# A change to a kernel

A Trainium2 kernel in raw Bass. Each change is traced through the code before it is run; then its result is given, and at the end why.

## The inputs

From the reference program:

~~~python
D_MODEL = 1024
BATCH = 1
SEQ = 1024
DEPTH = 1
MIX_WIDTH = D_MODEL
SGU_WIDTH = MIX_WIDTH // 2
SGU_GROUPS = 8
SGU_GROUP_DIM = SGU_WIDTH // SGU_GROUPS
CHUNK = 128
DIFF_WIDTH = MIX_WIDTH - SGU_WIDTH
DIFF_HEADS = 4
DIFF_HEAD_DIM = DIFF_WIDTH // (2 * DIFF_HEADS)
DIFF_V_DIM = 2 * DIFF_HEAD_DIM
Q_BLOCK = 128
REL_BUCKETS = 32
REL_MAX_DIST = 128
PEER_HEADS = 8
PEER_N_KEYS = 128
PEER_EXPERTS = PEER_N_KEYS * PEER_N_KEYS
PEER_TOPK = 16
PEER_KEY_DIM = 256
PEER_HALF = PEER_KEY_DIM // 2
PEER_TOKEN_BLOCK = 128
IN_COLS = 2 * SGU_WIDTH + 3 * DIFF_WIDTH
N_ADA = 6
EPS = 1e-6
kernel_name = "hybrid_sgu_diffattn_peer_block"
_drawn_inputs = setup_inputs
def setup_inputs(seed: int = 0) -> dict:
    key = jax.random.key(seed)
    ks = jax.random.split(key, 20)
    f32 = jnp.float32
    D = D_MODEL
    nrm = lambda k, shape, s: jax.random.normal(k, shape, f32) * s
    return {
        "x": nrm(ks[0], (BATCH, SEQ, D), 1.0),
        "c": nrm(ks[1], (BATCH, D), 1.0),
        "w_ada": nrm(ks[2], (DEPTH, D, N_ADA * D), 0.5 * D ** -0.5),
        "b_ada": nrm(ks[3], (DEPTH, N_ADA * D), 0.01),
        "norm_g": 1.0 + nrm(ks[4], (DEPTH, 4, D), 0.05),
        "w_in": nrm(ks[5], (DEPTH, D, IN_COLS), D ** -0.5),
        "sgu_ln_g": 1.0 + nrm(ks[6], (DEPTH, SGU_WIDTH), 0.05),
        "sgu_ln_b": nrm(ks[7], (DEPTH, SGU_WIDTH), 0.01),
        "sgu_w": nrm(ks[8], (DEPTH, SGU_GROUPS, CHUNK, CHUNK), CHUNK ** -0.5),
        "sgu_b": 1.0 + nrm(ks[9], (DEPTH, SGU_GROUPS, CHUNK), 0.1),
        "diff_lambda": nrm(ks[10], (DEPTH, 4, DIFF_HEAD_DIM), 0.1),
        "diff_subln_g": 1.0 + nrm(ks[11], (DEPTH, DIFF_V_DIM), 0.05),
        "rel_bias": nrm(ks[12], (REL_BUCKETS, DIFF_HEADS), 0.5),
        "w_out": nrm(ks[13], (DEPTH, MIX_WIDTH, D), MIX_WIDTH ** -0.5),
        "peer_w_query": nrm(ks[14], (DEPTH, D, PEER_HEADS * PEER_KEY_DIM), D ** -0.5),
        "peer_sub_keys": nrm(ks[15], (DEPTH, PEER_HEADS, 2, PEER_N_KEYS, PEER_HALF), PEER_HALF ** -0.5),
        "peer_u": nrm(ks[16], (DEPTH, PEER_EXPERTS, D), D ** -0.5),
        "peer_v": nrm(ks[17], (DEPTH, PEER_EXPERTS, D), D ** -0.5),
    }
def setup_inputs(seed=0):
    import zlib
    import numpy as np
    out = dict(_drawn_inputs(seed))
    spreads = {}
    factors = {'sgu_ln_b': 5.417}
    for name, (base, spread) in spreads.items():
        noise = np.random.default_rng([zlib.crc32(name.encode()), seed]).standard_normal(out[name].shape)
        drawn = base * np.exp(spread * noise) if base else spread * noise
        out[name] = __import__('jax').numpy.asarray(drawn.astype(out[name].dtype))
    for name, factor in factors.items():
        out[name] = (out[name] * factor).astype(out[name].dtype)
    return out
~~~

## The kernel

This version passes the check below. Parts that the changes do not touch are left out, as marked.

~~~python
import math
import concourse.bass as bass
from concourse import mybir
from contextlib import ExitStack
import numpy as np
F32 = mybir.dt.float32
F32R = mybir.dt.float32r
U32 = mybir.dt.uint32
I32 = mybir.dt.int32
ALU = mybir.AluOpType
ACT = mybir.ActivationFunctionType
AX = mybir.AxisListType
P = 128
D = 1024
DC = D // P
S = 1024
TT = S // P
HALF = 512
HEADS = 8
TOPK = 16
NKEY = 128
HC = 2 * HEADS
ETILES = NKEY
NQ = HC
LOWEST = -3.0e38
GT = 8
GBLK = 32
EPS = 1e-6
NG = 3
ND = TT - NG
T0 = NG * P
TD = ND * P
# ... lines 33 to 41 stand in the diff
    def __init__(self, nc, ctx, h_rows, u_rows, v_rows):
        sb = lambda n, s, d=F32: ctx.enter_context(nc.sbuf_tensor(n, s, d, side="right"))
# ... lines 44 to 50 stand in the diff
        self.index_ready = [sem(f"row_index_ready{i}") for i in range(NG)]
        self.fetched = [sem(f"fetched{i}") for i in range(NBUF)]
        self.consumed, self.gelu_done, self.coef_done = sem("row_consumed"), sem("row_gelu"), sem("row_coef")
    @staticmethod
    def step(n):
        return n // (NG * PICKS), n // PICKS % NG, n % PICKS
    def fetch(self, pool, nc, n):
        table, tile, k = self.step(n)
        if table == 0 and k % TOPK == 0:
            pool.wait_ge(self.index_ready[tile], k // TOPK + 1)
        if n >= NBUF:
            pool.wait_ge(self.consumed, n - NBUF + 1)
        rows = (self.u_rows, self.v_rows)[table]
        nc.gpsimd.indirect_dma_start(self.buf[:, n % NBUF], None, rows,
                                     bass.IndirectOffsetOnAxis(ap=self.at[:, tile, k:k + 1], axis=0)).then_inc(self.fetched[n % NBUF], 16)
# ... lines 66 to 72 stand in the diff
            nc.vector.tensor_tensor(self.act[:], self.act[:], self.gate[:], ALU.mult).then_inc(self.coef_done, 1)
            dve.wait_ge(self.coef_done, 1)
        dve.wait_ge(self.fetched[n % NBUF], 16 * (n // NBUF + 1))
        if n:
            dve.wait_ge(self.consumed, n)
        row, pick = self.buf[:, n % NBUF], self.act[:, tile, k:k + 1]
        if table == 0:
# ... lines 80 to 91 stand in the diff
            want = min(want, Rows.U_STEPS - done)
        elif gelu_at is None:
            gelu_at, want = e, 0
        steps.append((done, done + want))
        done += want
    return steps, done, gelu_at
class Chain:
    def __init__(self, eng, sem):
        self.eng, self.sem, self.n = eng, sem, 0
# ... lines 101 to 110 left out
def loop(nc, eng, start, end):
    return nc.Fori(start, end, engines=[eng.engine], hint_back_edge=True)
def route_and_up(nc, h_hi, h_lo, stage, columns, ident, cols, keys_t, v_cols, v_in, a_in, g_raw, g_in, scores, act_d, gate_d, rows):
    with ExitStack() as ctx:
        sb = lambda n, s, d=F32: ctx.enter_context(nc.sbuf_tensor(n, s, d))
        sem = lambda n: ctx.enter_context(nc.semaphore(n))
        raw, c_hi, c_lo = columns.raw, columns.hi, columns.lo
# ... lines 118 to 122 left out
        g_buf = sb("g_buf", [P, ETILES, GBLK])
# ... lines 124 to 137 left out
        pick = sb("pick", [P, 2, TOPK, TOPK])
# ... lines 139 to 163 left out
        dve_step = sem("dve_step")
        last_n = NQ + ETILES - 1
        steps, in_up, gelu_at = row_schedule()
# ... lines 167 to 171 left out
        def _(sp):
# ... lines 173 to 178 left out
            with loop(nc, sp, 0, HEADS) as u:
                load_ahead(2 * u, 0)
                for c in range(2):
                    sp.wait_ge(sc_copied, 2 * u + c + 1)
                    dst = scores[NG:, bass.ds(u, 1), :, c, :].rearrange("a h t n -> t (a h) n")
                    sp.dma_start(dst, sc_out[:, c, NG:]).then_inc(sc_stored[c], 16)
                load_ahead(2 * u + 1, 1)
            for c in range(2):
                sp.wait_ge(sc_stored[c], 16 * HEADS)
            def next_scores(i):
                if i >= 2:
                    sp.wait_ge(head_read, NG * HEADS + i - 1)
                sp.dma_start(sc_in[:, i % 2], heads[NG * HEADS + i]).then_inc(sc_loaded[i % 2], 16)
# ... lines 192 to 196 left out
            for e in range(ETILES):
# ... lines 198 to 204 left out
                if g == GROUPS + 4:
                    sp.wait_ge(g_stored, 16 * (GROUPS // 4))
                    for part in gate_parts(gate_d, 0):
                        sp.dma_start(g_raw[0][:, part[0]].rearrange("p b j t -> p b (j t)"), part[1]).then_inc(g_in[0], 16)
                sp.wait_ge(res_done, e + NQ + 1)
                sp.dma_start(act_d[e], res[:, e % 2, 0:TD]).then_inc(res_out[e % 2], 16)
            sp.wait_ge(lo_done, NQ + ETILES)
            for b in range(2):
                sp.dma_start(stage[:, (2 + b) * D:(3 + b) * D], v_cols[b]).then_inc(v_in[b], 16)
            for b in range(2):
                sp.wait_ge(res_out[b], 16 * ETILES // 2)
# ... lines 216 to 218 left out
        def _(act):
# ... lines 220 to 223 left out
            def queries(u):
# ... lines 225 to 231 left out
                for c in range(2):
                    act.wait_ge(sc_mm, 2 * u + c + 1)
                    act.wait_ge(sc_stored[c], 16 * u)
                    act.wait_ge(head_read, NG * u)
# ... lines 236 to 239 left out
            def gates_copy(g):
                if g == 0:
                    for c in range(2):
                        act.wait_ge(sc_stored[c], 16 * HEADS)
                    act.wait_ge(head_read, NG * HEADS)
# ... lines 245 to 249 left out
            def second_gates(g):
# ... lines 251 to 254 left out
                for half in range(2):
                    if g or half:
                        act.wait_ge(p_ready, 2 * g + half)
# ... lines 258 to 261 left out
                    act.wait_ge(d_ready, 2 * g + half + 1)
# ... lines 263 to 267 left out
            for e in range(ETILES):
# ... lines 269 to 271 left out
                if e == 2:
                    act.wait_ge(tile_routed, 1)
                    nc.scalar.activation(rows.gate[:], rows.gate[:], ACT.Exp).then_inc(exp_done, 1)
# ... lines 275 to 290 left out
        def _(pe):
            def up(n, b, halves=(0, 1), t0=T0, width=HD):
                pe.wait_ge(hi_done, n + 1)
                pe.wait_ge(lo_done, n + 1)
                if not isint(n) or n >= 2:
                    pe.wait_ge(res_done, n - 1)
                for k in range(DC):
                    for i, (w, h) in enumerate(((c_hi, h_hi), (c_hi, h_lo), (c_lo, h_hi))):
                        for half in halves:
                            a = t0 + half * width
                            mm = pe.matmul(ps_up[:, b, half, 0:width], w[:, b, k], h[:, k, a:a + width],
                                           start=(k == 0 and i == 0), stop=(k == DC - 1 and i == 2))
                mm.then_inc(up_done, 1)
            def head(u, first):
                for b in range(2):
                    n = 2 * u + b
                    up(n, b, halves=(1,) if first else (0, 1), t0=0, width=HALF)
# ... lines 308 to 319 left out
            with loop(nc, pe, 1, HEADS) as u:
                head(u, False)
            pe.wait_ge(sc_copied, 2 * HEADS)
            def turn(r, copied):
                pe.wait_ge(gates_done, r + 1)
                if copied is not None:
                    pe.wait_ge(g_copied, copied)
                for i in range(3):
                    mm = pe.transpose(ps_s[:, 1, i], rt[:, i], ident[:])
                mm.then_inc(turned, 1)
            def gates(g, b, after_turn=None):
                pe.wait_ge(p_ready, 2 * g + 2)
                pe.wait_ge(q_ready, g + 1)
                if after_turn is not None:
                    pe.wait_ge(turn_copied, after_turn)
                if not isint(g) or g >= 2:
                    pe.wait_ge(g_copied, g - 1)
                for t in range(GT):
                    mm = pe.matmul(ps_g[:, b, t], first_hot[:, b, t], second_gate[:, b, t], start=True, stop=True)
                mm.then_inc(g_done, 1)
            def pairs(s, first, last):
                with loop(nc, pe, first, last) as w:
                    for b in range(2):
                        up(16 * s + 2 * w + b + NQ, b)
# ... lines 344 to 363 stand in the diff
        def _(pool):
            nc.gpsimd.iota(iota_i[:], [[1, NKEY]], base=0, channel_multiplier=0).then_inc(consts, 1)
            pool.wait_ge(consts, 1)
            nc.gpsimd.tensor_copy(iota[:], iota_i[:]).then_inc(consts, 1)
            for n in range(in_up + NBUF):
                rows.fetch(pool, nc, n)
        @block.vector
        def _(dve):
            ch = Chain(dve, dve_step)
            def lo(n):
                dve.wait_ge(hi_done, n + 1)
                nc.vector.tensor_tensor(c_lo[:, n % 2], raw[:, n % 2], c_hi[:, n % 2].bitcast(F32), ALU.subtract).then_inc(lo_done, 1)
            def route(sc, idx_out, shifted_out):
# ... lines 377 to 394 left out
                ch.done(nc.vector.tensor_tensor(cand[:], top[:, 0].unsqueeze(2).to_broadcast([P, TOPK, TOPK]),
                                                top[:, 1].unsqueeze(1).to_broadcast([P, TOPK, TOPK]), ALU.add))
                flat = cand[:].rearrange("p a b -> p (a b)")
                flat2 = cand2[:].rearrange("p a b -> p (a b)")
                ch.sync()
                ch.done(nc.vector.max(best[:, 0:8], flat))
                ch.sync()
                ch.done(nc.vector.max_index(pos[:, 0:8], best[:, 0:8], flat))
                ch.done(nc.vector.match_replace(flat2, best[:, 0:8], flat, LOWEST))
# ... lines 404 to 412 left out
                ch.done(nc.vector.tensor_tensor(
                    pick[:], pos2[:].unsqueeze(3).to_broadcast([P, 2, TOPK, TOPK]),
                    iota[:, 0:TOPK].unsqueeze(1).unsqueeze(1).to_broadcast([P, 2, TOPK, TOPK]), ALU.is_equal))
                ch.sync()
                ch.done(nc.vector.tensor_tensor(pick[:], pick[:],
                                                topf[:].unsqueeze(2).to_broadcast([P, 2, TOPK, TOPK]), ALU.mult))
                ch.sync()
                ch.done(nc.vector.tensor_reduce(idx_out, pick[:], AX.X, ALU.add))
# ... lines 421 to 423 left out
            def row_head(tile, u):
                at = slice(u * TOPK, u * TOPK + TOPK)
                head = route([sc_out[:, c, tile] for c in range(2)], idx[:, :, at], rows.gate[:, tile, at])
                next(head)
                next(head)
                nc.vector.scalar_tensor_tensor(out=rows.at[:, tile, at], in0=idx[:, 1, at], scalar=float(NKEY), in1=idx[:, 0, at],
                                               op0=ALU.mult, op1=ALU.add).then_inc(rows.index_ready[tile], 1)
                dve.wait_ge(rows.index_ready[tile], u + 1)
            for u in range(HEADS):
                lo(2 * u + 2)
                dve.wait_ge(sc_copied, 2 * u + 2)
# ... lines 435 to 440 stand in the diff
                ch.reset()
            dve.sem_inc(tile_routed, 1)
            def normalise(out, e, count):
                ch.done(nc.vector.tensor_reduce(esum[:, 0:count], e, AX.X, ALU.add))
                ch.sync()
                ch.done(nc.vector.reciprocal(einv[:, 0:count], esum[:, 0:count]))
                ch.sync()
                ch.done(nc.vector.tensor_tensor(out, e, einv[:, 0:count].unsqueeze(2).to_broadcast([P, count, TOPK]), ALU.mult))
                ch.sync()
            def finish_gates(r):
                dve.wait_ge(exp_done, r + 2)
                if r >= 1:
                    dve.wait_ge(turned, r)
                ch.done(nc.vector.tensor_copy(rt[:, 0:2], idx[:]))
                normalise(rt[:, 2].rearrange("p (h k) -> p h k", h=HEADS), expd[:], HEADS)
                dve.sem_inc(gates_done, 1)
            def copy_turned(r):
# ... lines 458 to 463 left out
                ch.done(nc.vector.tensor_scalar(minus_gate_t[:], ps_s[:, 1, 2], -1.0, None, ALU.mult))
                ch.sync()
                dve.sem_inc(turn_copied, 1)
            def first_hots(g):
                if g >= 2:
                    dve.wait_ge(g_done, g - 1)
                t0 = GT * (g % 16)
                nc.vector.tensor_tensor(first_hot[:, g % 2], iota[:].unsqueeze(1).to_broadcast([P, GT, NKEY]),
# ... lines 472 to 481 stand in the diff
                if e // 16 < ND:
                    if e % 2 == 0:
                        i = e // 2
                        at = slice(i % HEADS * TOPK, i % HEADS * TOPK + TOPK)
                        dve.wait_ge(sc_loaded[i % 2], 16 * (i // 2 + 1))
                        head = route([sc_in[:, i % 2, c] for c in range(2)], idx[:, :, at], shifted[:, at])
# ... lines 488 to 501 stand in the diff
NGROUP = ETILES // GROUP
def gate_parts(gate_d, m):
    n = TD // GBLK // GROUP
    for i in range(GROUP):
        b = slice(n * i, n * i + n)
        yield b, gate_d[b, :, bass.ds(GROUP * m, GROUP), :].rearrange("b p j t -> p b (j t)")
def down_and_finish(nc, stage, act_d, gate_d, v_cols, v_in, a_in, g_raw, g_in, x_mid, gain, out, rows):
    with ExitStack() as ctx:
        sb = lambda n, s, d=F32: ctx.enter_context(nc.sbuf_tensor(n, s, d))
        sem = lambda n: ctx.enter_context(nc.semaphore(n))
        a_raw = stage[:, 0:2 * TD].rearrange("p (b t) -> p b t", b=2)
        x_rows = stage[:, 0:2 * D].rearrange("p (b n) -> p b n", b=2)
        v_raw = stage[:, 2 * D:4 * D].rearrange("p (b n) -> p b n", b=2)
        v_hi = sb("v_hi", [P, 2, GROUP, D], F32R)
        v_lo = sb("v_lo", [P, 2, GROUP, D], F32R)
# ... lines 517 to 523 stand in the diff
        rr = sb("y_rr", [P, TT])
        eps = sb("y_eps", [P, 1])
# ... lines 526 to 537 stand in the diff
            def gates_in(m, p, j):
                if j == 0 and not (isinstance(m, int) and m < 1):
                    sp.wait_ge(coef, GROUP * m)
                b, src = list(gate_parts(gate_d, m + 1))[j]
                sp.dma_start(g_raw[1 - p][:, b].rearrange("p b j t -> p b (j t)"), src).then_inc(g_in[1 - p], 16)
            def load(m, j):
                e = GROUP * m + j
                b = j % 2
                if isinstance(m, int) and m == 0 and j < 2:
                    return
                sp.wait_ge(coef_lo, e - 1)
                sp.dma_start(a_raw[:, b], act_d[bass.ds(e, 1)].rearrange("o p t -> (o p) t")).then_inc(a_in[b], 16)
                sp.wait_ge(vlo_done, e - 1)
                sp.dma_start(v_raw[:, b], v_cols[bass.ds(e, 1)].rearrange("o p d -> (o p) d")).then_inc(v_in[b], 16)
            def group(m, p, last=False):
                for j in range(GROUP):
# ... lines 554 to 559 stand in the diff
                group(2 * w, 0)
# ... lines 561 to 578 stand in the diff
            def split(m, p, j):
# ... lines 580 to 586 stand in the diff
            def two(w):
# ... lines 588 to 649 stand in the diff
                if j == 0:
                    dve.wait_ge(g_in[p], 16 * GROUP * (m // 2 + 1))
                dve.wait_ge(a_in[b], 16 * (2 * m + j // 2 + 1))
# ... lines 653 to 699 stand in the diff
DH = 64
VD = 128
NADA = 6
NW = 4
NL = 3
LAM_INIT = 0.8 - 0.6 * math.exp(-0.3 * 0)
RB = 32
RLEN = 3 * P - 1
SGU_G = 8
SW = 512
class Weights:
    def __init__(self, nc, ctx, w_in, stage):
        sb = lambda n, d=F32: ctx.enter_context(nc.sbuf_tensor(n, [P, 2, DC, COLW], d))
        sem = lambda n: ctx.enter_context(nc.semaphore(n))
        self.source = w_in
        self.raw = stage[:].rearrange("p (b k n) -> p b k n", b=2, k=DC)
        self.hi, self.lo = sb("wi_hi", F32R), sb("wi_lo", F32R)
# ... lines 717 to 725 left out
    def split_lo(self, nc, dve, g):
        dve.wait_ge(self.hi_done, g + 1)
        nc.vector.tensor_tensor(self.lo[:, g % 2], self.raw[:, g % 2], self.hi[:, g % 2].bitcast(F32), ALU.subtract).then_inc(self.lo_done, 1)
class Columns:
    def __init__(self, nc, ctx, stage):
        sem = lambda n: ctx.enter_context(nc.semaphore(n))
        self.raw = stage[:, 2 * D:4 * D].rearrange("p (b k n) -> p b k n", b=2, k=DC)
        self.hi, self.lo = (ctx.enter_context(nc.sbuf_tensor(n, [P, 2, DC, P], F32R)) for n in ("col_hi", "col_lo"))
        self.loaded = [sem("col_in0"), sem("col_in1")]
        self.hi_done, self.lo_done = sem("col_hi_done"), sem("col_lo_done")
        self.ps = ctx.enter_context(nc.psum_tensor("ps_up", [P, 2, 2, HALF], F32))
def modulate_and_norm(nc, x, c_col, w_ada, b_ada, g_col, ident, ones, c_silu, x_t, mod_cols, gain1, gain2, w, z_t, z_n):
    with ExitStack() as ctx:
        sb = lambda n, s, d=F32: ctx.enter_context(nc.sbuf_tensor(n, s, d))
        sems = []
        def sem(n):
            sems.append(ctx.enter_context(nc.semaphore("f1_" + n)))
            return sems[-1]
        wbuf, xs = z_t[:, 0:NW], z_n
        modb = (gain1, gain2)
        squares = w.raw[:, 0, 0:D // COLW].rearrange("p k n -> p (k n)")
# ... lines 747 to 759 left out
        x_ld = [sem(f"x_in{i}") for i in range(TT)]
        ready, silu_done, wide_done, ident_done = sem("ready"), sem("silu"), sem("wide"), sem("ident")
        chunk_used, mod_mm, mod_done, cols_mm, cols_done = map(sem, "chunk_used mod_mm mod_done cols_mm cols_done".split())
        sq_done, rt_done, inv_done, scaled, x_turned, x_copied = map(sem, "sq rt inv scaled turned copied".split())
        block = ctx.enter_context(nc.Block())
        @block.sync
        def _(sp):
            sp.dma_start(craw[:], c_col).then_inc(c_in, 16)
            for n in range(2 * DC):
# ... lines 769 to 771 left out
                if n == NW:
                    sp.dma_start(bias.rearrange("p a b -> p (a b)"), b_ada[0:1, 0:2 * D].to_broadcast([P, 2 * D])).then_inc(b_in, 16)
                    sp.dma_start(gcol[:], g_col).then_inc(g_in, 16)
            sp.wait_ge(sq_done, TT)
            w.load(sp, 0)
        @block.scalar
        def _(act):
# ... lines 779 to 786 left out
            for t in range(TT):
                act.wait_ge(x_ld[t], 16)
                if t >= 1:
                    act.wait_ge(sq_done, t)
                nc.scalar.activation(squares, xs[:, t], ACT.Square, accum_out=ssq[:, t:t + 1]).then_inc(sq_done, 1)
                act.wait_ge(sq_done, t + 1)
                nc.scalar.activation(root[:, t:t + 1], ssq[:, t:t + 1], ACT.Sqrt, bias=eps[:], scale=1.0 / D).then_inc(rt_done, 1)
# ... lines 794 to 836 left out
        def _(dve):
# ... lines 838 to 841 left out
            def scale_rows(t):
                dve.wait_ge(rt_done, t + 1)
                nc.vector.reciprocal(inv[:, t:t + 1], root[:, t:t + 1]).then_inc(inv_done, 1)
                dve.wait_ge(inv_done, t + 1)
                nc.vector.tensor_scalar(xs[:, t], xs[:, t], inv[:, t:t + 1], None, ALU.mult).then_inc(scaled, 1)
            for i in range(2):
# ... lines 848 to 854 left out
                nc.vector.tensor_tensor(modb[i][:], ps_m[:].rearrange("p a b -> p (a b)"), bias[:, i], ALU.add).then_inc(mod_done, 1)
            dve.wait_ge(cols_mm, 2)
            dve.wait_ge(g_in, 16)
            nc.vector.scalar_tensor_tensor(out=mod_cols[:, 0], in0=ps_c[:, :, 0], scalar=1.0, in1=gcol[:, 0],
                                           op0=ALU.add, op1=ALU.mult).then_inc(cols_done, 1)
            w.split_lo(nc, dve, 0)
    return sems
def affine_cols(nc, dve, out, src, scale, shift, step, before):
    nc.vector.tensor_tensor(out, src, scale.unsqueeze(2).to_broadcast([P, DC, P]), ALU.mult).then_inc(step, 1)
    dve.wait_ge(step, before + 1)
    nc.vector.tensor_tensor(out, out, shift.unsqueeze(2).to_broadcast([P, DC, P]), ALU.add).then_inc(step, 1)
def in_project(nc, w, w_ada, b_ada, norm_g, g_col, ident, ones, c_silu, x_t, mod_cols, gain1, gain2, h_hi, h_lo, z_t, z_n, sgu_ln, spent):
    with ExitStack() as ctx:
        sb = lambda n, s, d=F32: ctx.enter_context(nc.sbuf_tensor(n, s, d))
        sem = lambda n: ctx.enter_context(nc.semaphore("f2_" + n))
        NG = 10
# ... lines 871 to 878 left out
        ps = ctx.enter_context(nc.psum_tensor("ps_z", [P, 2, 2, HALF], F32))
# ... lines 880 to 882 left out
        part = [z_n[:, NW], z_n[:, NW + 1]]
# ... lines 884 to 890 left out
        sliced, mod_mm, summed, mod_done, cols_mm, cols_done = map(sem, "sliced mod_mm summed mod_done cols_mm cols_done".split())
        block = ctx.enter_context(nc.Block())
        @block.sync
        def _(sp):
# ... lines 895 to 900 left out
            def rows(r):
                if r in (1, 2):
                    sp.wait_ge(mod_done, r + 1)
                sp.dma_start(bias_at[r], b_ada[0:1, (2 + r) * D:(3 + r) * D].to_broadcast([P, D])).then_inc(bias_in, 16)
                if r < 2:
                    sp.dma_start(norm_gain, norm_g[2 * r + 1:2 * r + 2, :].to_broadcast([P, D])).then_inc(gain_in, 16)
            first, second = range(NW), range(NW, DC)
# ... lines 908 to 931 left out
        def _(act):
# ... lines 933 to 936 left out
            for g in range(NG):
                for j in range(2 if g < 6 else 4):
                    m = 2 * g + j if g < 6 else 12 + 4 * (g - 6) + j
                    act.wait_ge(mm_done, m + 1)
                    if g < 6:
                        func = ACT.Gelu_apprx_tanh if m < 4 else ACT.Copy
                        nc.scalar.activation(z_t[:, m], ps[:, j], func).then_inc(copied, 1)
# ... lines 944 to 959 left out
        def _(pe):
            passes = ((w.hi, h_hi), (w.hi, h_lo), (w.lo, h_hi))
            def features(v, b):
                pe.wait_ge(w.lo_done, 2 * v + b + 1)
                for j in range(2):
                    m = 4 * v + 2 * b + j
                    first = isinstance(v, int) and b == 0
# ... lines 967 to 992 left out
            def total(r, b):
                pe.wait_ge(sliced, DC * r + DC)
                pe.wait_ge(mod_done, r + 1)
                for half in range(2):
                    mm = pe.matmul(ps_m[:, half], ones[:], part[b][:, half * HALF:half * HALF + HALF], start=True, stop=True)
                mm.then_inc(mod_mm, 1)
# ... lines 999 to 1015 left out
        def _(dve):
# ... lines 1017 to 1020 left out
            for k in range(DC):
                nc.vector.tensor_scalar(x_t[:, k], x_t[:, k], mod_cols[:, 0, k:k + 1], mod_cols[:, 1, k:k + 1],
                                        ALU.mult, ALU.add).then_inc(h_full, 1)
# ... lines 1024 to 1027 left out
            def row(r):
                dst = part[r % 2]
                for k in range(DC):
                    n = DC * r + k
                    dve.wait_ge(w_ld[n % NW], 16 * (n // NW + 1))
                    if k == 0:
                        if r >= 2:
                            dve.wait_ge(mod_mm, r - 1)
                        nc.vector.tensor_scalar(dst, chunk[n % NW], c_silu[:, 0:1], None, ALU.mult).then_inc(sliced, 1)
                    else:
                        dve.wait_ge(sliced, n)
                        nc.vector.scalar_tensor_tensor(out=dst, in0=chunk[n % NW], scalar=c_silu[:, k:k + 1], in1=dst,
                                                       op0=ALU.mult, op1=ALU.add).then_inc(sliced, 1)
            def finish(r):
                dve.wait_ge(mod_mm, r + 1)
                dve.wait_ge(bias_in, 16 * (r + 1) if r < 2 else 16 * ROWS)
                gain = (gain1, gain2)[r][:] if r < 2 else bias_at[r]
                nc.vector.tensor_tensor(gain, ps_m[:].rearrange("p a b -> p (a b)"), bias_at[r], ALU.add).then_inc(summed, 1)
                if r < 2:
                    dve.wait_ge(summed, r + 1)
                    dve.wait_ge(gain_in, 16 * (r + 1))
                    nc.vector.tensor_tensor(gain, gain, norm_gain, ALU.mult).then_inc(mod_done, 1)
                else:
                    dve.wait_ge(summed, r + 1)
# ... lines 1052 to 1063 left out
            nc.vector.scalar_tensor_tensor(out=mod_cols[:, 2], in0=ps_c[:, :, 0], scalar=1.0, in1=gcol[:, 2],
                                           op0=ALU.add, op1=ALU.mult).then_inc(cols_done, 1)
# ... lines 1066 to 1087 left out
def mix(nc, z_t, z_n, stage, sgu_wt, sgu_b, lam_p, subln_col, rel_bias, bucket_hot, tbl_d, ident, cat_hi, cat_lo, w_out, wo_ld):
    with ExitStack() as ctx:
        sb = lambda n, s, d=F32: ctx.enter_context(nc.sbuf_tensor(n, s, d))
        sem = lambda n: ctx.enter_context(nc.semaphore("mx_" + n))
# ... lines 1092 to 1142 left out
        def _(sp):
# ... lines 1144 to 1148 left out
            for half in range(2):
                src = sgu_b.rearrange("(a b) t -> b a t", b=2)[half:half + 1].to_broadcast([DH, SGU_G // 2, P])
                sp.dma_start(bt[half * DH:half * DH + DH], src).then_inc(bt_ld, 16)
            sp.wait_ge(tb_copied, HEADS_A)
            rows = logit_row[:, 0:HEADS_A * HALF].rearrange("p (h m) -> p h m", h=HEADS_A)
            sp.dma_start(tbl_d.rearrange("h p m -> p h m"), rows[:, :, 0:RLEN]).then_inc(tb_st, 16)
# ... lines 1155 to 1158 left out
            for k in range(2):
                sp.dma_start(stage[:, (2 + k) * D:(3 + k) * D], w_out[:, k]).then_inc(wo_ld[k], 16)
# ... lines 1161 to 1169 left out
        def _(act):
# ... lines 1171 to 1190 left out
            def exps(w, m):
                n = (ORDER[m][1] + 1) * P
                act.wait_ge(max_done, PAIR * w + m + 1)
                for c in range(2):
                    nc.scalar.activation(logit[:, m % NL, c, 0:n], logit[:, m % NL, c, 0:n], ACT.Exp, bias=nmax[:, m % 2, c:c + 1],
                                         accum_out=ssum[:, m % 2, c:c + 1]).then_inc(exp_done, 1)
# ... lines 1197 to 1202 left out
            def squares(w, m):
# ... lines 1204 to 1208 left out
                nc.scalar.activation(sq_row[:], o_all[:, i, bass.ds(col * VD, VD)], ACT.Square,
                                     accum_out=osq[:, i, bass.ds(col, 1)]).then_inc(sq_sum, 1)
# ... lines 1211 to 1232 left out
        def _(pe):
# ... lines 1234 to 1268 left out
            def turn(w, m):
                pe.wait_ge(comb_done, PAIR * w + m + 1)
                if m:
                    pe.wait_ge(t_copied, PAIR * w + m)
                for j in range(ORDER[m][1] + 1):
                    mm = pe.transpose(ps_t[:, j], att[:, m % 2, j * P:j * P + P], ident[:])
                mm.then_inc(t_done, 1)
# ... lines 1276 to 1305 left out
        def _(dve):
# ... lines 1307 to 1312 left out
            nc.vector.tensor_reduce(lamd[:], lamw[:], AX.X, ALU.add).then_inc(ready, 1)
            nc.vector.tensor_scalar(sgs[:], sg[:], 1.0 - LAM_INIT, None, ALU.mult).then_inc(ready, 1)
# ... lines 1315 to 1320 left out
            def mixed(c):
# ... lines 1322 to 1325 left out
                nc.vector.tensor_tensor(a, ps_l[:, c % 2, 0:SW].rearrange("p (g t) -> p g t", g=4), bt[:], ALU.add).then_inc(mix_b, 1)
                dve.wait_ge(mix_b, c + 1)
                nc.vector.tensor_tensor(a, a, z_t[:, 0:4, c * P:c * P + P], ALU.mult).then_inc(mix_u, 1)
# ... lines 1329 to 1342 left out
            def near(w, m):
# ... lines 1344 to 1349 left out
                nc.vector.tensor_tensor(logit[:, m % NL, :, k0:k0 + width], ps_near[:, :, 0:width], bias, ALU.add).then_inc(near_done, 1)
            def maximum(w, m):
# ... lines 1352 to 1358 left out
                nc.vector.tensor_scalar(nmax[:, m % 2], mx[:, m % 2], -1.0, None, ALU.mult).then_inc(max_done, 1)
            def combine(w, m):
# ... lines 1361 to 1373 left out
                nc.vector.scalar_tensor_tensor(out=att[:, b, 0:n], in0=logit[:, m % NL, 1, 0:n], scalar=fac[:, b:b + 1],
                                               in1=logit[:, m % NL, 0, 0:n], op0=ALU.mult, op1=ALU.add).then_inc(comb_done, 1)
            def output(w, m):
                dve.wait_ge(o_mm, PAIR * w + m + 1)
                col = (2 * w + ORDER[m][0]) * VD
                nc.vector.tensor_scalar(o_all[:, ORDER[m][1], bass.ds(col, VD)], ps_o[:, m % 2, 0:VD], sinv[:, m % 2, 0:1], None,
                                        ALU.mult).then_inc(o_done, 1)
            ch.reset()
            dve.sem_inc(pair_free, 1)
            with loop(nc, dve, 0, HEADS_A // 2) as w:
                nc.vector.tensor_scalar(pair_qk[:, 0:2], z_t[:, bass.ds(4 + 2 * w, 2)], DH ** -0.5, None, ALU.mult).then_inc(pair_ready, 1)
# ... lines 1385 to 1415 left out
def out_project_and_norm(nc, x, w_out, h_hi, h_lo, mod_cols, gain1, ident, stage, wo_ld, cols, columns, x_mid, h_rows):
    with ExitStack() as ctx:
        sb = lambda n, s, d=F32: ctx.enter_context(nc.sbuf_tensor(n, s, d))
        sem = lambda n: ctx.enter_context(nc.semaphore("op_" + n))
# ... lines 1420 to 1429 left out
        ps_y = columns.ps
# ... lines 1431 to 1433 left out
        w_hid, w_lod, y_mm, ysq, yrt, yin, y_gain, x_new = map(sem, "w_hi w_lo y_mm ysq yrt yin y_gain x_new".split())
# ... lines 1435 to 1501 left out
        def _(pe):
# ... lines 1503 to 1513 left out
            def turn(t):
                pe.wait_ge(xr_done, t + 1)
                if t >= 2:
                    pe.wait_ge(hf_done, 2 * (t - 2) + 1)
                    pe.wait_ge(rows_done, min(t - 1, NG))
                for k in range(DC):
                    mm = pe.transpose(ps_x[:, t % 2, k], xr[:, t % 2, k * P:k * P + P], ident[:])
                mm.then_inc(xt_done, 1)
# ... lines 1522 to 1596 left out
def layout(d):
# ... lines 1598 to 1600 left out
    rows = [0, 1, 2, 5, 3, 4]
# ... lines 1602 to 1627 left out
def build(nc, t, scratch="Internal"):
    dram = lambda n, s: nc.dram_tensor(n, s, F32, kind=scratch).ap()
    x_mid = dram("x_mid", (S, D))
# ... lines 1631 to 1634 left out
    with ExitStack() as ctx:
        sb = lambda n, s, d=F32: ctx.enter_context(nc.sbuf_tensor(n, s, d))
# ... lines 1637 to 1640 left out
        with ExitStack() as inner:
# ... lines 1642 to 1648 left out
            with nc.sbuf_tensor("z_t", [P, 12, S], F32) as z_t, nc.sbuf_tensor("z_n", [P, TT, 2 * SW], F32) as z_n:
# ... lines 1650 to 1667 left out
            rows = Rows(nc, ctx, h_rows, t["u_rows"], t["v_cols"].rearrange("j p d -> (j p) d"))
# ... lines 1669 to 1680 left out
~~~

## The check

Each version is built for the chip and then run in the instruction-level simulator with its race detector on. The run must end, and the outputs must be finite and agree with the reference within bounds. A version can fail by a data race, a semaphore race, a deadlock, NaN or inf, wrong values, a read of memory that it has not written, or a refusal by the build. The simulator fills memory that was never written with NaN and refuses most reads of bytes that still belong to an earlier tile. The race detector takes semaphore waits and drains, with what follows from them, as order. Queue order serves between TensorE's matmuls and transposes, except in the row-tile case below; on another engine it does not order a compute instruction's write after an earlier compute instruction's read, whatever the distance. It also counts as data races, when nothing orders them, two engines on one PSUM bank and 32-partition quadrant, reads included; two matmuls from different row tiles of one tiling mode into one bank and quadrant; and two Pool instructions in which different Q7 cores both read or both write the same 16 partitions, the cores being counted from each operand's start partition. A wait on an engine's compute instruction covers its earlier compute instructions. Most reads of SBUF or PSUM bytes last written under another tensor's name are refused, padding included.

## Change 1, to the kernel above

~~~diff
--- before.py
+++ after.py
@@ -33,9 +33,10 @@
 HD = TD // 2
 NBUF = 4
 PICKS = HEADS * TOPK
-HEAD_STEPS = 1
+HEAD_STEPS = 2
 GROUPS = ND * P // GT
-LAG = 18
+LAG = 19
+HELD = min(ND, 4) - (ND > 4)
 class Rows:
     STEPS = 2 * NG * PICKS
     U_STEPS = NG * PICKS
@@ -44,7 +45,6 @@
         sem = lambda n: ctx.enter_context(nc.semaphore(n))
         self.h, self.u_rows, self.v_rows = h_rows, u_rows, v_rows
         self.buf = sb("fetched", [P, NBUF, D])
-        self.acc = sb("row_sum", [P, NG, D])
         self.at = sb("row_index", [P, NG, PICKS], U32)
         self.gate = sb("row_gate", [P, NG, PICKS])
         self.act = sb("row_act", [P, NG, PICKS])
@@ -66,7 +66,7 @@
     def gelu(self, act, nc):
         act.wait_ge(self.consumed, self.U_STEPS)
         nc.scalar.activation(self.act[:], self.act[:], ACT.Gelu_apprx_tanh).then_inc(self.gelu_done, 1)
-    def use(self, dve, nc, n):
+    def use(self, dve, nc, n, total=None):
         table, tile, k = self.step(n)
         if n == self.U_STEPS:
             dve.wait_ge(self.gelu_done, 1)
@@ -80,12 +80,12 @@
             nc.vector.tensor_tensor_reduce(out=row, in0=row, in1=self.h[:, tile], scale=1.0, scalar=0.0,
                                            op0=ALU.mult, op1=ALU.add, accum_out=pick).then_inc(self.consumed, 1)
         elif k == 0:
-            nc.vector.tensor_scalar(self.acc[:, tile], row, pick, None, ALU.mult).then_inc(self.consumed, 1)
+            nc.vector.tensor_scalar(total[:, tile], row, pick, None, ALU.mult).then_inc(self.consumed, 1)
         else:
-            nc.vector.scalar_tensor_tensor(out=self.acc[:, tile], in0=row, scalar=pick, in1=self.acc[:, tile],
+            nc.vector.scalar_tensor_tensor(out=total[:, tile], in0=row, scalar=pick, in1=total[:, tile],
                                            op0=ALU.mult, op1=ALU.add).then_inc(self.consumed, 1)
 def row_schedule():
-    per_slot = [3] * ETILES
+    per_slot = [2] * 16 + [2, 3] * 32 + [4] * 16 + [4, 3] * 16
     done, steps, gelu_at = HEAD_STEPS * HEADS, [], None
     for e, want in enumerate(per_slot):
         if done < Rows.U_STEPS:
@@ -344,20 +344,21 @@
             pairs(0, 0, 8)
             for i in range(16):
                 up(16 + i + NQ, i % 2)
-                if i == 0:
+                if i >= LAG - 16:
+                    gates(16 + i - LAG, (i - LAG) % 2)
+                if i == LAG - 18:
                     turn(0, None)
-                elif i >= 2:
-                    gates(16 + i - LAG, i % 2)
             with loop(nc, pe, 2, ND + 1) as s:
                 for i in range(16):
                     up(16 * s + i + NQ, i % 2)
-                    gates(16 * s + i - LAG, i % 2, s if i == 1 else None)
-                    if i == 0:
-                        turn(s - 1, 16 * s - LAG)
-            for i in range(2):
-                up(16 * (ND + 1) + i + NQ, i)
-                gates(16 * (ND + 1) + i - LAG, i)
-            pairs(ND + 1, 1, 8)
+                    gates(16 * s + i - LAG, (i - LAG) % 2, s if i == LAG - 17 else None)
+                    if i == LAG - 18:
+                        turn(s - 1, 16 * s + i - LAG)
+            for i in range(4):
+                up(16 * (ND + 1) + i + NQ, i % 2)
+                if i < LAG - 16:
+                    gates(16 * (ND + 1) + i - LAG, (i - LAG) % 2)
+            pairs(ND + 1, 2, 8)
             for s in range(ND + 2, 8):
                 pairs(s, 0, 8)
         @block.gpsimd
@@ -435,6 +436,8 @@
                 row_head(0, u)
                 lo(2 * u + 3)
                 for tile in range(1, NG):
+                    if u == HEADS - 1 and tile == NG - 1:
+                        lo(2 * u + 4)
                     row_head(tile, u)
                 for n in range(HEAD_STEPS * u, HEAD_STEPS * u + HEAD_STEPS):
                     rows.use(dve, nc, n)
@@ -472,10 +475,10 @@
                                         idx_t[:, 0, t0:t0 + GT].unsqueeze(2).to_broadcast([P, GT, NKEY]), ALU.is_equal).then_inc(q_ready, 1)
             head = None
             for e in range(ETILES):
-                if e >= 1 and e + NQ + 1 <= last_n:
+                if e >= 2 and e + NQ + 1 <= last_n:
                     lo(e + NQ + 1)
                 r = e // 16 - 1
-                if e % 16 == 1 and 0 <= r < ND:
+                if e % 16 == LAG - 17 and 0 <= r < ND:
                     copy_turned(r)
                 if 0 <= e - LAG + 1 < GROUPS:
                     first_hots(e - LAG + 1)
@@ -488,14 +491,14 @@
                     next(head)
                     if e % 16 == 15:
                         dve.sem_inc(tile_routed, 1)
+                if e % 16 == 0 and 0 <= r < ND:
+                    finish_gates(r)
                 for n in range(*steps[e]):
                     rows.use(dve, nc, n)
                 if e == 4:
                     dve.wait_ge(exp_done, 1)
                     gates = rows.gate[:].rearrange("p g (h k) -> p (g h) k", k=TOPK)
                     normalise(gates, gates, NG * HEADS)
-                if e % 16 == 0 and 0 <= r < ND:
-                    finish_gates(r)
                 if e % 4 == 3:
                     ch.reset()
 GROUP = 4
@@ -517,7 +520,7 @@
         c_hi = sb("coef_hi", [P, 2, GROUP, TD], F32R)
         c_lo = sb("coef_lo", [P, 2, GROUP, TD], F32R)
         acc = sb("acc", [P, ND, D])
-        total = lambda t: rows.acc[:, t] if t < NG else acc[:, t - NG]
+        row_sum = sb("row_sum", [P, NG, D])
         gained = rows.buf[:, 0:2]
         ss = sb("y_ss", [P, TT])
         rs = sb("y_rs", [P, TT])
@@ -526,12 +529,21 @@
         ps = ctx.enter_context(nc.psum_tensor("ps_y", [P, 4, 2, HALF], F32))
         coef, coef_hi, coef_lo = sem("coef"), sem("coef_hi_done"), sem("coef_lo_done")
         vhi_done, vlo_done = sem("vhi_done"), sem("vlo_done")
-        y_mm, y_added = sem("y_mm"), sem("y_added")
+        group_mm, turn_mm, held_mm, turn_added = sem("group_mm"), sem("turn_mm"), sem("held_mm"), sem("turn_added")
         eps_ready = sem("y_eps_ready")
         x_in = [sem("x_in0"), sem("x_in1")]
         sq_done, root_done, inv_done, out_ready = sem("sq_done"), sem("root_done"), sem("inv_done"), sem("out_ready")
         stored = sem("stored")
         dve_step = sem("dve_step_b")
+        in_up, gelu_at = row_schedule()[1:]
+        turns = ND - HELD
+        tile_order = {0: [0, 1, 2, 3], 2: [HELD, 0, HELD + 1, 1, 2]}[turns]
+        final = list(range(NG)) + [NG + d for d in tile_order]
+        slot = lambda d: ps[:, min(d, HELD)]
+        flat = lambda d: slot(d).rearrange("p a b -> p (a b)")
+        is_held = lambda t: NG <= t < NG + HELD
+        summed = lambda t: row_sum[:, t] if t < NG else flat(t - NG) if is_held(t) else acc[:, t - NG]
+        result = lambda t: row_sum[:, t] if t < NG else acc[:, t - NG]
         block = ctx.enter_context(nc.Block())
         @block.sync
         def _(sp):
@@ -554,6 +566,7 @@
                     load(m, j)
                     if not last:
                         gates_in(m, p, j)
+            sp.wait_ge(rows.consumed, Rows.U_STEPS)
             group(0, 0)
             group(1, 1)
             with loop(nc, sp, 1, NGROUP // 2 - 1) as w:
@@ -561,18 +574,17 @@
                 group(2 * w + 1, 1)
             group(NGROUP - 2, 0)
             group(NGROUP - 1, 1, last=True)
-            sp.wait_ge(y_mm, ND * (NGROUP - 1))
-            for t in range(TT):
-                if t >= 2:
-                    sp.wait_ge(out_ready, t - 1)
+            for i, t in enumerate(final):
+                if i >= 2:
+                    sp.wait_ge(out_ready, i - 1)
                 else:
                     sp.wait_ge(coef_lo, ETILES)
-                sp.dma_start(x_rows[:, t % 2], x_mid[t * P:t * P + P]).then_inc(x_in[t % 2], 16)
-                if t >= 1:
-                    sp.wait_ge(out_ready, t)
-                    sp.dma_start(out[(t - 1) * P:t * P], total(t - 1)).then_inc(stored, 16)
+                sp.dma_start(x_rows[:, i % 2], x_mid[t * P:t * P + P]).then_inc(x_in[i % 2], 16)
+                if i >= 1:
+                    sp.wait_ge(out_ready, i)
+                    sp.dma_start(out[final[i - 1] * P:final[i - 1] * P + P], result(final[i - 1])).then_inc(stored, 16)
             sp.wait_ge(out_ready, TT)
-            sp.dma_start(out[(TT - 1) * P:TT * P], total(TT - 1)).then_inc(stored, 16)
+            sp.dma_start(out[final[-1] * P:final[-1] * P + P], result(final[-1])).then_inc(stored, 16)
             sp.wait_ge(stored, 16 * TT)
         @block.scalar
         def _(act):
@@ -580,7 +592,7 @@
                 b = j % 2
                 act.wait_ge(v_in[b], 16 * (2 * m + j // 2 + 1))
                 if not (isinstance(m, int) and m < 2):
-                    act.wait_ge(y_mm, ND * (m - 1))
+                    act.wait_ge(group_mm, m - 1)
                 nc.scalar.activation(v_hi[:, p, j], v_raw[:, b], ACT.Copy).then_inc(vhi_done, 1)
                 act.wait_ge(coef, GROUP * m + j + 1)
                 nc.scalar.activation(c_hi[:, p, j], a_raw[:, b], ACT.Copy).then_inc(coef_hi, 1)
@@ -588,62 +600,81 @@
                 for p in range(2):
                     for j in range(GROUP):
                         split(2 * w + p, p, j)
+            if gelu_at is None:
+                rows.gelu(act, nc)
             two(0)
             with loop(nc, act, 1, NGROUP // 2) as w:
                 two(w)
             act.wait_ge(eps_ready, 1)
-            for t in range(TT):
+            for i, t in enumerate(final):
                 if t < NG:
                     act.wait_ge(rows.consumed, Rows.STEPS)
+                elif is_held(t):
+                    act.wait_ge(held_mm, t - NG + 1)
                 else:
-                    act.wait_ge(y_added, ND * (NGROUP - 1) + t - NG + 1)
-                if t >= 2:
-                    act.wait_ge(sq_done, t - 1)
-                nc.scalar.activation(v_raw[:, t % 2], total(t), ACT.Square, accum_out=ss[:, t:t + 1]).then_inc(sq_done, 1)
-                act.wait_ge(sq_done, t + 1)
+                    act.wait_ge(turn_added, turns * (NGROUP - 1) + t - NG - HELD + 1)
+                if i >= 2:
+                    act.wait_ge(sq_done, i - 1)
+                nc.scalar.activation(v_raw[:, i % 2], summed(t), ACT.Square, accum_out=ss[:, t:t + 1]).then_inc(sq_done, 1)
+                act.wait_ge(sq_done, i + 1)
                 nc.scalar.activation(rs[:, t:t + 1], ss[:, t:t + 1], ACT.Sqrt, bias=eps[:], scale=1.0 / D).then_inc(root_done, 1)
         @block.tensor
         def _(pe):
-            def products(t, q, j):
-                p = q % 2
+            def products(d, p, j, opens, closes):
                 for i, (c, v) in enumerate(((c_hi, v_hi), (c_hi, v_lo), (c_lo, v_hi))):
                     for half in range(2):
-                        mm = pe.matmul(ps[:, (ND * q + t) % 4, half], c[:, p, j, t * P:t * P + P],
-                                       v[:, p, j, half * HALF:half * HALF + HALF],
-                                       start=(j == 0 and i == 0), stop=(j == GROUP - 1 and i == 2))
+                        mm = pe.matmul(slot(d)[:, half], c[:, p, j, d * P:d * P + P], v[:, p, j, half * HALF:half * HALF + HALF],
+                                       start=opens and j == 0 and i == 0, stop=closes and j == GROUP - 1 and i == 2)
                 return mm
-            def group(m, q, first=0):
-                for t in range(first, ND):
-                    pe.wait_ge(coef_lo, GROUP * m + GROUP)
-                    pe.wait_ge(vlo_done, GROUP * m + GROUP)
-                    pe.wait_ge(y_added, ND * m + t - 3)
+            def tile(m, p, d, first=False, last=False):
+                if d >= HELD:
+                    if not (isinstance(m, int) and m == 0 and d == HELD):
+                        pe.wait_ge(turn_added, turns * m + d - HELD)
                     for j in range(GROUP):
-                        mm = products(t, q, j)
-                    mm.then_inc(y_mm, 1)
+                        mm = products(d, p, j, True, True)
+                    mm.then_inc(turn_mm, 1)
+                    return
+                for j in range(GROUP):
+                    mm = products(d, p, j, first, last)
+                if last:
+                    mm.then_inc(held_mm, 1)
+                elif d == tile_order[-1]:
+                    mm.then_inc(group_mm, 1)
+            def group(m, p, last=False):
+                pe.wait_ge(coef_lo, GROUP * m + GROUP)
+                pe.wait_ge(vlo_done, GROUP * m + GROUP)
+                for d in tile_order:
+                    tile(m, p, d, last=last)
+            at_once = [HELD, 0, 1] if turns else tile_order
             for j in range(GROUP):
                 pe.wait_ge(coef_lo, j + 1)
                 pe.wait_ge(vlo_done, j + 1)
-                for t in range(4):
-                    mm = products(t, 0, j)
-                    if j == GROUP - 1:
-                        mm.then_inc(y_mm, 1)
-            group(0, 0, first=4)
-            for m in range(1, 4):
-                group(m, m)
-            with loop(nc, pe, 1, NGROUP // 4) as w:
-                for q in range(4):
-                    group(4 * w + q, q)
+                for d in at_once:
+                    mm = products(d, 0, j, True, d >= HELD)
+                    if j == GROUP - 1 and d >= HELD:
+                        mm.then_inc(turn_mm, 1)
+            if turns:
+                tile(0, 0, HELD + 1)
+                tile(0, 0, 2, first=True)
+            else:
+                mm.then_inc(group_mm, 1)
+            with loop(nc, pe, 0, NGROUP // 2 - 1) as w:
+                group(2 * w + 1, 1)
+                group(2 * w + 2, 0)
+            group(NGROUP - 1, 1, last=True)
         @block.vector
         def _(dve):
             nc.vector.memset(eps[:], EPS).then_inc(eps_ready, 1)
-            def add(m, t):
-                part = ps[:, (ND * m + t) % 4].rearrange("p a b -> p (a b)")
-                dve.wait_ge(y_mm, ND * m + t + 1)
+            def add(m, i):
+                d = HELD + i
+                dve.wait_ge(turn_mm, turns * m + i + 1)
                 if m == 0:
-                    nc.vector.tensor_copy(acc[:, t], part).then_inc(y_added, 1)
+                    nc.vector.tensor_copy(acc[:, d], flat(d)).then_inc(turn_added, 1)
                     return
-                dve.wait_ge(y_added, ND * m - ND + t + 1)
-                nc.vector.tensor_tensor(acc[:, t], part, acc[:, t], ALU.add).then_inc(y_added, 1)
+                dve.wait_ge(turn_added, turns * (m - 1) + i + 1)
+                nc.vector.tensor_tensor(acc[:, d], flat(d), acc[:, d], ALU.add).then_inc(turn_added, 1)
+            def use(n):
+                rows.use(dve, nc, n, row_sum)
             def product(m, p, j, i=None):
                 b = j % 2
                 e = GROUP * m + j
@@ -653,47 +684,49 @@
                 a = a_raw[:, b].rearrange("p (k t) -> p k t", t=GBLK)
                 nc.vector.tensor_tensor(a, a, g_raw[p][:, :, j], ALU.mult).then_inc(coef, 1)
                 if i is not None:
-                    rows.use(dve, nc, i)
+                    use(i)
                 dve.wait_ge(vhi_done, e + 1)
                 nc.vector.tensor_tensor(v_lo[:, p, j], v_raw[:, b], v_hi[:, p, j].bitcast(F32), ALU.subtract).then_inc(vlo_done, 1)
                 if i is not None:
-                    rows.use(dve, nc, i + 1)
+                    use(i + 1)
                 dve.wait_ge(coef_hi, e + 1)
                 nc.vector.tensor_tensor(c_lo[:, p, j], a_raw[:, b], c_hi[:, p, j].bitcast(F32), ALU.subtract).then_inc(coef_lo, 1)
             for j in range(GROUP):
                 product(0, 0, j)
-            first = done = row_schedule()[1]
+            done = in_up
             def due(m, j):
-                return first + (Rows.STEPS - first) * (GROUP * m + j + 1) // (GROUP * NGROUP - GROUP)
+                return in_up + (Rows.STEPS - in_up) * (GROUP * m + j + 1) // (GROUP * NGROUP - GROUP)
             for m in range(NGROUP - 1):
                 for j in range(GROUP):
                     pair = done + 2 <= due(m, j)
                     product(m + 1, (m + 1) % 2, j, done if pair else None)
                     done += 2 * pair
-                    for t in range(ND * j // GROUP, ND * (j + 1) // GROUP):
-                        add(m, t)
+                    if j % 2 == 0 and j // 2 < turns:
+                        add(m, j // 2)
                     while done < due(m, j):
-                        rows.use(dve, nc, done)
+                        use(done)
                         done += 1
-            for t in range(TT):
-                if t >= NG:
-                    add(NGROUP - 1, t - NG)
-                    dve.wait_ge(y_added, ND * (NGROUP - 1) + t - NG + 1)
+            for i, t in enumerate(final):
+                if t < NG:
+                    dve.wait_ge(rows.consumed, Rows.STEPS)
+                elif is_held(t):
+                    dve.wait_ge(held_mm, t - NG + 1)
                 else:
-                    dve.wait_ge(rows.consumed, Rows.STEPS)
-                if t >= 2:
-                    dve.wait_ge(out_ready, t - 1)
-                nc.vector.tensor_tensor(gained[:, t % 2], total(t), gain[:], ALU.mult).then_inc(dve_step, 1)
-                dve.wait_ge(root_done, t + 1)
+                    add(NGROUP - 1, t - NG - HELD)
+                    dve.wait_ge(turn_added, turns * (NGROUP - 1) + t - NG - HELD + 1)
+                if i >= 2:
+                    dve.wait_ge(out_ready, i - 1)
+                nc.vector.tensor_tensor(gained[:, i % 2], summed(t), gain[:], ALU.mult).then_inc(dve_step, 1)
+                dve.wait_ge(root_done, i + 1)
                 nc.vector.reciprocal(rr[:, t:t + 1], rs[:, t:t + 1]).then_inc(inv_done, 1)
-                dve.wait_ge(inv_done, t + 1)
-                dve.wait_ge(dve_step, t + 1)
-                dve.wait_ge(x_in[t % 2], 16 * (t // 2 + 1))
-                nc.vector.scalar_tensor_tensor(out=total(t), in0=gained[:, t % 2], scalar=rr[:, t:t + 1], in1=x_rows[:, t % 2],
+                dve.wait_ge(inv_done, i + 1)
+                dve.wait_ge(dve_step, i + 1)
+                dve.wait_ge(x_in[i % 2], 16 * (i // 2 + 1))
+                nc.vector.scalar_tensor_tensor(out=result(t), in0=gained[:, i % 2], scalar=rr[:, t:t + 1], in1=x_rows[:, i % 2],
                                                op0=ALU.mult, op1=ALU.add).then_inc(out_ready, 1)
         @block.gpsimd
         def _(pool):
-            for n in range(row_schedule()[1] + NBUF, Rows.STEPS):
+            for n in range(in_up + NBUF, Rows.STEPS):
                 rows.fetch(pool, nc, n)
 COLW = 256
 HEADS_A = 4
~~~

### Trace

1. Hunks, in the diff's order.
   - Constants: `HEAD_STEPS` 1→2, `LAG` 18→19, new `HELD`.
   - `Rows`: `self.acc` removed; `use` takes `total`.
   - `row_schedule`: new `per_slot`.
   - PE gate schedule: positions of `gates`/`turn`, tail `pairs(ND + 1, 2, 8)`.
   - DVE head: `lo(2 * u + 4)` at the last tile of u = 7. The e loop starts `lo` at e = 2, `copy_turned` moves to e%16 == 2, `finish_gates` moves ahead of the row uses.
   - Down phase: `row_sum` [P,3,1024]; semaphores `group_mm`, `turn_mm`, `held_mm`, `turn_added`; three output tiles stay in PSUM, two share slot 3; final order `final`.
   - SP, ACT, PE, DVE and Pool streams follow these; GELU goes to the down phase when `gelu_at` is None.

2. Constants. ND = 5 and NG = 3, so HELD = min(5,4) − 1 = 3 and turns = 2. `tile_order` = [3,0,4,1,2] and `final` = [0,1,2,6,3,7,4,5]. `ps_y` is [P,4,2,512] fp32, all 8 banks. `slot(0..2)` hold banks 0-5; `slot(3)` and `slot(4)` are both banks 6-7.

3. Row schedule. The length is 16+64+16+32 = 128. The sum is 32+160+64+112 = 368. With 16 head steps, done = 384 = U_STEPS exactly at e = 127, so `gelu_at` stays None and `in_up` = 384. Does anything then use row 384 without GELU? `use(384)` waits `gelu_done` 1, and ACT runs `rows.gelu` before `two(0)`, its wait `consumed` 384 already met. The first Pool part fetches 0..387; fetch 387 waits `consumed` 384, which the DVE reaches. The second starts at 388. Contiguous.

4. `lo` moved. Before, n = 18 came at e = 1; now it comes at u = 7, tile 2, and e = 2 gives 19. Nothing is skipped or doubled. Can `lo(18)` block? It waits `hi_done` 19, which goes back to up(16). That needs `lo_done` 17 (already issued in u = 7) and `sc_copied` 16, whose ACT wait is `head_read` 21, met after u = 6. The ACT lines placing hi(18) are left out. The printed waits that need head 7 complete (`tile_routed` at e == 2, `gates_copy(0)`) are for later work. No cycle shows.

5. Gates on PE. At s = 1, i = 3..15 give g = 0..12, with b = (i−19)%2 equal to g%2. s = 2, i = 0 gives g = 13; s = 5, i = 15 gives 76; the tail gives 77, 78, 79, and GROUPS = 80. `turn(s-1)` at i = 1 waits `g_copied` 16s−18, the same value as before and again just after gates 16s−18. `gates(16s-17, 1, s)` still waits `turn_copied`. The tail ups cover e = 96..99 and pairs start at e = 100.

6. DVE side. `copy_turned(0)` at e = 18 precedes `first_hots(0)` at e = 18. At e = 16s+2 the previous tile's last group, 16s−17, was made at e = 16s+1. So `idx_t` is replaced between tiles. `finish_gates` still follows `next(head)`; row uses touch neither `rt` nor `expd`. ACT's lines for `second_gates` are left out.

7. `row_sum` is first written at k == 0 under its own name by `tensor_scalar`. 12 KiB leaves `Rows` and 12 KiB arrives in the down phase, so no space growth there.

8. PE first group. For each j the tiles [3,0,1] run with start at j == 0, i == 0 in separate banks. Tile 3 raises `turn_mm` to 1. `tile(0,0,4)` waits `turn_added` 1, given by `add(0,0)` at DVE m = 0, j = 0. `tile(0,0,2,first=True)` opens banks 4-5 and gives `group_mm` 1. Middle group m: tile 3 waits `turn_added` 2m, tile 4 waits 2m+1; the adds for m−1 make 2m. Last, m = 31: tile 3 waits 62, `add(31,0)` waits `turn_mm` 63, and tile 4 waits 63 of `turn_added`. This moves. Held groups never see a second start, and other slots are other banks, so their written bits survive.

9. Operand reuse. ACT's `v_hi[:, p]` for m = 2 waits `group_mm` 1, counted at tile 2, the last in `tile_order`; PE matmuls complete in order, so all reads of parity p are over. `c_hi` follows on the same ACT stream, and `v_lo`/`c_lo` follow `vhi_done`/`coef_hi`.

10. Stage reuse at the end. ACT overwrites `v_raw[:, 0]` after `consumed` 768. `due(30,2)` = 384+380 = 764, so four uses remain: two within the last product, two after it. The last one follows the `v_lo` of e = 127. `x_rows` waits `coef_lo` 128, then `out_ready` i−1. Both hold.

11. Final stage, held tiles. Take i = 4, t = 3, d = 0: `summed(3)` is `flat(0)`, PSUM banks 0-1. ACT does `act.wait_ge(held_mm, 1)`, `act.wait_ge(sq_done, 3)`, then `activation(v_raw[:, 0], summed(t), ACT.Square, ...)`, reading those banks on all partitions. DVE does `dve.wait_ge(held_mm, 1)`, `dve.wait_ge(out_ready, 3)`, then `tensor_tensor(gained[:, 0], summed(t), gain[:], ALU.mult)`, reading the same banks. Does a wait order the two reads?

12. ACT before DVE? DVE's `root_done` i+1 = 5 stands after its PSUM read; the last one before it is `root_done` 4, from the previous tile. DVE before ACT? ACT waits no `dve_step`, `inv_done` or `out_ready`. `sq_done` is ACT's own. The SP's x loads feed only DVE. So neither order exists. The same holds for i = 6 (banks 2-3) and i = 7 (banks 4-5). In the version before, both engines read SBUF here (`rows.acc`, `acc`), where this was harmless.

13. The Trainium skill's PSUM page says that ScalarE-read with VectorE-read of one bank and quadrant raises a collision and returns wrong data, reads included. The check counts it as a data race too.

14. Remaining. Turned tiles are safe: after `add`, both engines read `acc` in SBUF, ordered by `turn_added` 62+i'+1. `result(t)` for a held tile writes `acc[:, d]`, otherwise unused, and its store waits `out_ready`. Each PSUM-reading DVE op has only one PSUM input, which is legal.

15. Weighing. No hang, build refusal or value fault shows in the printed lines. The unordered ACT and DVE reads of banks 0-5 exist on every schedule. The forecast is a data race by PSUM bank conflict in the final stage.

Verdict before the run: it fails with a data race (chance of passing: 5 in 100).

### Result

The version failed with a data race.

~~~text
PsumBankConflict: PSUM bank conflict (core 0): DVE READ(ps_y) and the earlier Activation READ(ps_y) both use PSUM bank 0, partitions 0-31, and nothing orders them: the earlier instruction is Activation instruction #2243 and engine DVE is only synchronized with Activation instructions through #2242.
Prior Instruction I-17318 : ACT Activation wait:S[sq_done]>=3 out=[dt.float32@stage_set+2048:[[4096, 128], [1, 1024]], dt.float32@y_ss_set+3:[[8, 128], [1, 1]]] in=[dt.float32@ps_y_set:[[4096, 128], [1, 1024]], 0, 1, 0] func=ActivationFunctionType.Square  update:S[sq_done]++1
Current Instruction I-20050 : DVE TensorTensor wait:S[out_ready]>=3 out=[dt.float32@fetched_set:[[4096, 128], [1, 1024]]] in=[dt.float32@ps_y_set:[[4096, 128], [1, 1024]], dt.float32@gain2_set:[[1024, 128], [1, 1024]]] op=AluOpType.mult  update:S[dve_step_b]++1
~~~

## Trying a fix

Steps 11 and 12 found this: `y_ss_set+3`, `sq_done`>=3 and `out_ready`>=3 mark t = 3, i = 4. ACT's #2243 is its Square; DVE knows #2242 only. DVE must wait `sq_done` i + 1 before reading any held tile, which also covers i = 6 and 7.

~~~diff
--- before.py
+++ after.py
@@ -712,4 +712,5 @@
                 elif is_held(t):
                     dve.wait_ge(held_mm, t - NG + 1)
+                    dve.wait_ge(sq_done, i + 1)
                 else:
                     add(NGROUP - 1, t - NG - HELD)
~~~

Each Square now completes before the DVE read of the same banks; ACT's next tile reads other banks or SBUF. ACT waits `sq_done` i + 1 itself before going on, so later increments are ordered. For a held tile ACT needs `held_mm` and its own counts, and PE gives `held_mm` 1 before tile 4 needs `turn_added` 63, so no cycle forms. No memory is added. The remaining risk is a fault in the last tiles that the stop at i = 4 hid. Chance of passing: 91 in 100.

The patched version passed the check.

The run confirms that one DVE wait on `sq_done` i + 1 clears the check at every held tile; the patched version was not run on a chip. The patch cures the fault by ordering DVE's read after the Square. The try's "must" is too strict: a wait in ACT for DVE's multiply, before the Square, would order the two reads as well. It gives up the possible overlap of Square and multiply at held tiles. DVE's `held_mm` wait stays but is now implied, since ACT waits it first. The pass does not show that indices 6 and 7 would each have failed alone.

## Why change 1 failed

The rule comes from the check: two engines on one PSUM bank and 32-partition quadrant must be ordered, reads included. A shared wait on the matmul orders each reader after PE, not the readers against each other.

The earlier kernel read these sums from SBUF, which protected both lines.

Results on a chip can be wrong, by the page that step 13 names. Whether the two reads overlap in time there is not run.

The trace in hindsight. The forecast was right. Steps 11 and 12 decided it. Recounted: 368 + 16 = 384, gates 0 to 79, `due(30, 2)` = 764, and final index 4 for tile 3. Steps 4 and 6 rested partly on left-out ACT lines. The patched version keeps the same lines there, so the simulator raised no objection to them; the chip is not run. Banks 2-3 and 4-5, also named in step 12, have the same pair of reads by the code, though the message names only bank 0.

To carry over. When a change puts accesses of two engines, reads included, on one PSUM bank and 32-partition quadrant, check that something orders one access after the other; a wait that both share on an earlier instruction, such as the matmul here, does not.
